# A change to a kernel

A Trainium2 kernel in raw Bass. Each change is traced through the code before it is run; then its result is given, and at the end why.

## The inputs

From the reference program:

~~~python
D_MODEL = 1024
BATCH = 1
SEQ = 512
DEPTH = 1
GRID_W = 64
CTX_LEN = 256
N_MOD = 6
DIFF_HEADS = 4
DIFF_DH = 64
DIFF_VD = 2 * DIFF_DH
ATTN_WIDTH = DIFF_HEADS * DIFF_VD
HY_WIDTH = D_MODEL - ATTN_WIDTH
HY_ORDER = 2
HY_DIRS = 2
HY_EMB_DIM = 33
HY_BANDS = (HY_EMB_DIM - 1) // 2
HY_FILTER_ORDER = 64
HY_DECAY_TARGET = 1e-2
HY_FAST_DECAY_PCT = 0.3
HY_SLOW_DECAY_PCT = 1.5
Q_COLS = DIFF_HEADS * 2 * DIFF_DH
K_COLS = Q_COLS
V_COLS = ATTN_WIDTH
HY_COLS = (HY_ORDER + 1) * HY_WIDTH
IN_COLS = Q_COLS + K_COLS + V_COLS + HY_COLS
MIX_WIDTH = ATTN_WIDTH + HY_WIDTH
D_FF = 2816
SHORT_CONV = 3
ROPE_BASE = 10000.0
QBLOCK = 128
EPS = 1e-6
F32 = jnp.float32
MEM_LEN = 256
MIX_WIDTH_2 = D_MODEL
HGRN_WIDTH = MIX_WIDTH_2 // 2
MLSTM_WIDTH = MIX_WIDTH_2 - HGRN_WIDTH
HGRN_HEADS = 4
HGRN_HEAD_DIM = HGRN_WIDTH // HGRN_HEADS
MLSTM_HEADS = 4
MLSTM_HEAD_DIM = MLSTM_WIDTH // MLSTM_HEADS
CONV_WIDTH = 5
XATTN_HEADS = 4
XATTN_HEAD_DIM = D_MODEL // XATTN_HEADS
CHUNK = 64
def setup_inputs(seed=0):
    out = dict(first_inputs(seed))
    for name, value in second_inputs(seed + 1).items():
        if name != "x":
            out[name + "_2"] = value
    return out
def setup_inputs(seed=0):
    import zlib
    import numpy as np
    out = dict(_drawn_inputs(seed))
    spreads = {}
    factors = {'norm_mix': 8.0,
     'norm_ffn': 8.0,
     'lam_q1': 8.0,
     'lam_k1': 8.0,
     'lam_q2': 3.715,
     'lam_k2': 24.747,
     'subln': 8.0,
     'hy_conv_b': 8.0,
     'hy_freq': 8.0,
     'hy_norm': 8.0,
     'ffn_conv_b': 8.0,
     'norm_xattn_2': 8.0,
     'norm_mem_2': 7.825,
     'hgrn_norm_2': 2.779,
     'mlstm_conv_b_2': 8.0,
     'mlstm_norm_2': 3.15,
     'norm_mlp_2': 6.518}
    for name, (base, spread) in spreads.items():
        noise = np.random.default_rng([zlib.crc32(name.encode()), seed]).standard_normal(out[name].shape)
        drawn = base * np.exp(spread * noise) if base else spread * noise
        out[name] = __import__('jax').numpy.asarray(drawn.astype(out[name].dtype))
    for name, factor in factors.items():
        out[name] = (out[name] * factor).astype(out[name].dtype)
    return out
~~~

## The kernel

This version passes the check below. Parts that the changes do not touch are left out, as marked.

~~~python
import math
from contextlib import ExitStack
import concourse.bass as bass
from concourse import mybir
import numpy as np
F32 = mybir.dt.float32
I32 = mybir.dt.int32
ALU = mybir.AluOpType
ACT = mybir.ActivationFunctionType
AX = mybir.AxisListType.X
P = 128
D = 1024
L = 512
CTX = 256
MEM = 256
KD = D // P
NT = L // P
HEADS = 4
DH = 64
KEYS = CTX + L
FFT = KEYS // P
# ... lines 22 to 41 left out
PCOL = {}
# ... lines 43 to 47 left out
CCOL = {}
NCON = 0
# ... lines 50 to 55 stand in the diff
EARLY_MOD_AT = {"Kim_0_0": ["mod_0"], "Kim_0_3": ["mod_1"], "Kre_1_2": ["mod_2"], "Kim_1_1": ["mod_3"]}
MOD_AT = {at: [f"mod_{4 + n}"] for n, at in enumerate(
    [("Z", 0, 1), ("y", 0, 0), ("y", 0, 1), ("y", 0, 2), ("y", 0, 3), ("Z", 1, 1), ("Z", 1, 3), ("y", 1, 0)])}
def job_plan():
# ... lines 60 to 64 left out
        spectra += [f"Kre_{o}_{m}" for m in range(HC)] + [f"Kim_{o}_{m}" for m in range(HC)] + [f"Knyq_{o}"]
    for n in spectra:
# ... lines 67 to 73 stand in the diff
            j += [f"s_{n // NT}_{n % NT}_{m}_{e}" for m in (1, 0) for e in range(2)]
        if 2 <= n < HEADS * NT + 2:
            j += [f"wt_{(n - 2) // NT}_{(n - 2) % NT}_{e}" for e in range(2)]
        if n in HY_STEPS:
            j += [f"hy_{HY_STEPS.index(n)}"]
# ... lines 79 to 97 left out
    slabs2 = ["hi", "hg", "mq", "mk", "mv", "mo"]
    hg = hgrn_groups()
    for n, kind in enumerate(slabs2):
# ... lines 101 to 139 left out
    return {n: i for i, n in enumerate(j)}
def hgrn_groups():
# ... lines 142 to 146 left out
            out.append([f"lv_{h}_{bs}" for h in hs])
        out.append([f"lv_{h}_256" for h in hs] + [f"lv_{h}_512_{n}" for h in hs for n in range(2)])
# ... lines 149 to 155 stand in the diff
        a = FFH[0] // 2 * half
        s += [("up", n, f"up_{4 * n + 3}") for n in range(a, a + FFH[half] // 2)]
        s += [("down", n, f"down_{2 * n + 1}") for n in range(4 * half, 4 * half + 4)]
    s += [(f"in2", n, f"{k}_3") for n, k in enumerate(["hq", "ff", "fb", "hi", "hg", "mq", "mk", "mv", "mo"])]
    s += [("out2", n, f"out2_{4 * n + 3}") for n in range(2)]
    s += [("xk", n, f"xk_{4 * n + 3}") for n in range(2)] + [("xv", n, f"xv_{n}_1") for n in range(2)]
    s += [("xq", n, f"xq_{4 * n + 3}") for n in range(2)]
    s += [("xo", n, f"out3_{4 * n + 3}") for n in range(2)]
# ... lines 164 to 177 stand in the diff
    n += [(f"norm_o_{h}", 1) for h in range(HEADS)]
    n += [("norm_hy", HC)]
# ... lines 180 to 187 left out
def two_blocks(nc, io, out_dram):
# ... lines 189 to 194 left out
    with ExitStack() as ctx:
# ... lines 196 to 198 left out
        def sem(name):
            if name not in sems:
                sems[name] = ctx.enter_context(nc.semaphore(name))
            return sems[name]
# ... lines 203 to 206 left out
        arena = sb("arena", [P, TILES, 512])
# ... lines 208 to 227 left out
        def parts(name, a, n):
            return nc.alloc_sbuf_tensor_at(name, [P, n, 512], R32, offset=arena_at + 4 * 512 * a)[:]
        def tile(a):
            return arena[:, a, :]
# ... lines 232 to 241 left out
        Adft = words(0, 4 * 1024).rearrange("p (t f) -> p t f", t=NT)
# ... lines 243 to 254 left out
        hc = words(52, KD * CTX).rearrange("p (k t) -> p k t", k=KD)
# ... lines 256 to 262 left out
        mix = tiles(62, 8)
        hx1 = tiles(70, 8)
# ... lines 265 to 273 left out
        abuf = [words(8 + 3 * i, 2 * KEYS).rearrange("p (m t) -> p m t", m=2) for i in range(2)]
        obuf = tile(14)
        lam_in = words(80, 4 * DH).rearrange("p (a d) -> p a d", a=4)
# ... lines 277 to 282 stand in the diff
        ff_lo, ff_hi = parts("ff_lo", 16, FFH[0]), parts("ff_hi", 32, FFH[0])
        ffa = [tile(28 + n) for n in range(4)]
        hx = tiles(0, 8)
        hx_hi = parts("hx_hi", 62, 8)
        hx_lo = []
        for a, k in ((40, 4), (78, 2), (82, 2)):
            p_ = parts(f"hx_lo_{a}", a, k)
            hx_lo += [p_[:, n, :] for n in range(k)]
        W_hi_in2 = [parts(f"weights_hi_in2_{a}", a, 8).rearrange("p a c -> p (a c)") for a in (46, 54)]
# ... lines 292 to 298 left out
        mix2 = tiles(50, 8)
# ... lines 300 to 312 left out
        mix2_lo, mix2_hi = parts("mix2_lo", 50, 8), parts("mix2_hi", 42, 8)
        memT, hm, kmem = (words(a, KD * MEM).rearrange("p (k t) -> p k t", k=KD) for a in (16, 20, 28))
        hm_lo, hm_hi = (parts(n, a, 4).rearrange("p a c -> p (a c)").rearrange("p (k t) -> p k t", k=KD)
# ... lines 316 to 320 left out
        ao_lo, ao_hi = parts("ao_lo", 24, 8), parts("ao_hi", 16, 8)
        sq_lo, sq_hi = parts("sq_lo", 16, MH), parts("sq_hi", 32, MH)
# ... lines 323 to 332 left out
        def done(eng, name):
            eng.wait_ge(psum_full, jobs[name] + 1)
# ... lines 335 to 342 left out
        def loaded(eng, name):
            eng.wait_ge(sem("ld_" + name), 16)
        w_hi, w_lo = sem("w_hi"), sem("w_lo")
        x_hi, x_lo = sem("x_hi"), sem("x_lo")
        def slab_halves(kind, n):
            words_ = FFH[n // 4] * 256 if kind == "down" else 4096
# ... lines 349 to 354 stand in the diff
        sq_list = [(name, k, n) for name, (first, n) in norms.items() for k in range(n)]
        sq_count, c_ = [], {True: 0, False: 0}
# ... lines 357 to 369 left out
        def _(sp):
            def load(dst, src, name):
                sp.dma_start(dst, src).then_inc(sem("ld_" + name), 16)
            load(par[:], io["params"], "par")
            load(tile(60)[0:33, :], io["pos"], "pos")
            load(w123[0:64, 0:192], io["hy_w123"], "w123")
            load(con[:], io["consts"], "con")
            load(xin, io["xT"].rearrange("(k p) t -> p k t", p=P), "x")
            load(w4[0:64, :], io["hy_w4"], "w4")
            load(delta, io["delta"].partition_broadcast(P), "delta")
            def slot_free(s):
                if s >= 2:
                    done(sp, slab_list[s - 2][2])
# ... lines 383 to 393 left out
            load(Adft, io["dft"].rearrange("(t p) f -> p t f", p=P), "dft")
            slab("mod", 1, io["w_mod"], 512)
            load(lam_in, io["lam"].partition_broadcast(P).rearrange("p (a d) -> p a d", a=4), "lam")
            load(ctxT, io["ctxT"].rearrange("(k p) t -> p k t", p=P), "ctx")
            load(tiles(82, 2), io["rope"].rearrange("(a p) t -> p a t", p=P), "rope")
# ... lines 399 to 403 left out
            for n in range(3):
                slab("hy", n, io["w_in"], 1536 + 512 * n)
# ... lines 406 to 457 left out
            for k in range(KD):
                sp.wait_ge(normed, first + k + 1)
                sp.dma_start(out_dram[P * k:P * k + P, :], hx[:, k, :]).then_inc(sem("stored"), 16)
            sp.wait_ge(sem("stored"), 16 * KD)
        @block.tensor
        def _(pe):
            mm = nc.tensor.matmul
# ... lines 465 to 476 left out
            def landed(kind, n):
                s = slabs[kind, n][0]
                pe.wait_ge(w_landed[s % 2], 32 * (s // 2 + 1))
                return W[:, s % 2, :].rearrange("p (k c) -> p k c", k=KD)
# ... lines 481 to 495 left out
            def product(name, w, m, rhs, width=L, kk=KD):
                ps = begin(name)
                for k in range(kk):
                    ins = mm(ps[:, 0:width], w[:, k, P * m:P * m + P], rhs[:, k, 0:width], start=k == 0, stop=k == kk - 1)
                end(ins)
            def split_slab(kind, n):
                pe.wait_ge(w_lo, 2 * split_no[kind, n] + 2)
                s, _, end_ = slab_halves(kind, n)[1]
                k = end_ // 256 if kind == "down" else KD
                return [w[:, 0:end_].rearrange("p (k c) -> p k c", k=k) for w in (high(kind, n), W_lo[:, s, :])]
            def mm3(ps, lh, ll, rh, rl, start, stop):
                mm(ps, lh, rh, start=start, stop=False)
                mm(ps, lh, rl, start=False, stop=False)
                return mm(ps, ll, rh, start=False, stop=stop)
            seen_parts = [0]
            def operand(name, k):
                if name == "ao":
                    evicted(pe, f"xo_{k // 2}_{k % 2}")
                    return
                n = operand_no[name, k] + 1 - (KD if name == "mlp" else 0)
                if n > seen_parts[0]:
                    seen_parts[0] = n
                    pe.wait_ge(x_lo, n)
            def split_product(name, w, m, op, x2, width=L, order=range(KD)):
                ps = begin(name)
                c = slice(P * m, P * m + P)
                for n, k in enumerate(order):
                    operand(op, k)
                    ins = mm3(ps[:, 0:width], w[0][:, k, c], w[1][:, k, c], x2[0][:, k, 0:width], x2[1][:, k, 0:width],
                              n == 0, n == KD - 1)
                end(ins)
# ... lines 527 to 539 left out
            def first_products(kind, op, x2, width=L, middle=None, at=KD):
                w = split_slab(kind, 0)
                hi, lo = (lambda k, m, w_=w_: w_[:, k, P * m:P * m + P] for w_ in w)
                together([open_bank(f"{kind}_{m}") for m in range(4)], hi, lo, x2,
                         lambda k: pe.wait_ge(x_hi, operand_no[op, k] + 1), lambda k: operand(op, k), end, middle, at, width)
            def modulation(s):
                pe.wait_ge(sem("mod_summed"), s + 1)
                ps = begin(f"mod_{s}")
                for c in range(conditions(s)):
                    for m in range(4):
                        ins = mm(ps[:, 2 * m + c:2 * m + c + 1], mod_sums(s)[c][:, P * m:P * m + P], ones[:, 0:1], start=True, stop=True)
                end(ins)
            pe.wait_ge(sem("ones_ready"), 1)
            loaded(pe, "pos")
            loaded(pe, "w123")
            ps = begin("h1")
            end(mm(ps[0:64, :], w123[0:33, 0:64], posT[0:33, :], start=True, stop=True))
            for n in (1, 2):
                pe.wait_ge(sem("sin_done"), n)
                ps = begin(f"h{n + 1}")
                end(mm(ps[0:64, :], w123[0:64, 64 * n:64 * n + 64], hT[n - 1][0:64, :], start=True, stop=True))
            norm_sum("norm_x")
            pe.wait_ge(sem("sin_done"), 3)
            loaded(pe, "w4")
            for o in range(2):
                for t in range(NT):
                    for d in range(2):
                        ps = begin(f"h4_{o}_{t}_{d}")
                        end(mm(ps[:], hT[2][0:64, P * t:P * t + P], w4[0:64, 512 * (2 * o + d):512 * (2 * o + d) + 512],
                               start=True, stop=True))
            loaded(pe, "dft")
            for o in range(2):
# ... lines 572 to 575 left out
                for c, src in (("Kre", Psum_f[o]), ("Kim", Diff_f[o])):
                    for m in range(HC):
                        ps = begin(f"{c}_{o}_{m}")
                        f0 = (512 if c == "Kim" else 0) + P * m
                        for t in range(NT):
                            ins = mm(ps[:], Adft[:, t, f0:f0 + P], src[:, t, :], start=t == 0, stop=t == NT - 1)
# ... lines 582 to 584 left out
                for t in range(NT):
                    ins = mm(ps[0:1, :], Adft[:, t, 512:513], Psum_f[o][:, t, :], start=t == 0, stop=t == NT - 1)
                end(ins)
            norm_sum("norm_ctx", CTX)
            w = landed("k", 0)
            loaded(pe, "con")
            banks = [open_bank(f"k_{m}") for m in range(HEADS)]
            for k in range(KD):
                pe.wait_ge(sem("shifted"), k + 1)
                for m, ps in enumerate(banks):
                    ins = mm(ps[:], w[:, k, P * m:P * m + P], hx1[:, k, :], start=k == 0, stop=k == KD - 1)
                    if k == KD - 1:
                        end(ins)
            pe.wait_ge(sem("shifted"), 2 * KD)
            for m in range(HEADS):
                product(f"kc_{m}", w, m, hc, CTX)
            def rotate(c):
                for m in range(HEADS):
                    evicted(pe, f"{c}_{m}")
# ... lines 604 to 619 stand in the diff
                for n in range(2):
                    ps = begin(f"wt_{h}_{t}_{n}")
# ... lines 622 to 626 left out
            for m in range(HEADS):
                evicted(pe, f"kc_{m}")
            for n in range(HEADS * NT + 3):
                if n < HEADS * NT:
                    h, t = divmod(n, NT)
                    for m in (1, 0):
                        for e in range(2):
                            ps = begin(f"s_{h}_{t}_{m}_{e}")
                            end(mm(ps[:, 0:384], qT[64 * m:64 * m + 64, h, P * t:P * t + P],
                                   kall[64 * m:64 * m + 64, h, 384 * e:384 * e + 384], start=True, stop=True))
                if 2 <= n < HEADS * NT + 2:
# ... lines 638 to 643 stand in the diff
                if n >= 2 and (n - 2) % NT == NT - 1:
                    h = (n - 2) // NT
# ... lines 646 to 648 left out
                    for t in range(FFT):
                        evicted(pe, f"v_{t}")
                    ps = begin(f"o_{h}")
                    for j in range(FFT):
                        ins = mm(ps[:], vall[:, j, P * h:P * h + P], wT[j // 3][:, j % 3, :], start=j == 0, stop=j == FFT - 1)
# ... lines 654 to 656 left out
            for o in range(2):
                for c in range(HC):
                    if o == 0:
                        evicted(pe, f"hy_{c}")
                    else:
                        pe.wait_ge(sem("z_done"), c + 1)
                for t in range(NT):
                    ps = begin(f"zt_{o}_{t}")
                    for c in range(HC):
                        ins = nc.tensor.transpose(ps[:, P * c:P * c + P], u[:, c, P * t:P * t + P], ident)
# ... lines 667 to 672 stand in the diff
                        for t in range(NT):
                            ins = mm(ps[:], Adft[:, t, f0 + P * m:f0 + P * m + P], zt[:, t, :], start=t == 0, stop=t == NT - 1)
# ... lines 675 to 677 left out
                loaded(pe, "idft")
                for c in range(HC):
                    ps = begin(f"y_{o}_{c}")
                    for n, f in enumerate([0, 4, 1, 5, 2, 6, 3, 7]):
                        pe.wait_ge(sem("y_ready"), 8 * o + n + 1)
                        ins = mm(ps[:], Y[:, f, P * c:P * c + P], Bdft[:, f, :], start=n == 0, stop=n == 7)
# ... lines 684 to 689 left out
            first_products("out", "mix", (mix_hi, mix_lo), middle=lambda: norm_sum("norm_hy"), at=4)
            w = split_slab("out", 1)
            for m in range(4):
                split_product(f"out_{4 + m}", w, m, "mix", (mix_hi, mix_lo))
            norm_sum("norm_ffn")
            def up_jobs(half, u_, i, first=False):
                n0 = FFH[0] // 2 * half
                s, j0 = slabs["up", n0][0] + u_, jobs[f"up_{4 * n0}"]
                pe.wait_ge(w_lo, 2 * (split_no["up", n0] + u_ + 1) + 4 * i)
                wh, wl = (w[:, s % 2, :].rearrange("p (k a c) -> p k a c", k=KD, a=2) for w in (W_hi, W_lo))
                if u_ == 0:
# ... lines 701 to 703 left out
                    hi, lo = (lambda k, m, w_=w_: w_[:, k, m % 2, P * (m // 2):P * (m // 2) + P] for w_ in (wh, wl))
                    together([PS[n % 8] for n in js], hi, lo, (xn_hi, xn_lo), lambda k: pe.wait_ge(x_hi, operand_no["ffn", k] + 1),
                             lambda k: pe.wait_ge(x_lo, operand_no["ffn", k] + 1), lambda ins: ins.then_inc(psum_full, 1))
                    return
                for c in range(2):
                    for a in range(2):
                        n = j0 + 4 * u_ + 2 * c + a
                        pe.wait_ge(psum_free[n % 8], n // 8 + i)
                        for k in range(KD):
                            ins = mm3(PS[n % 8][:], wh[:, k, a, P * c:P * c + P], wl[:, k, a, P * c:P * c + P],
                                      xn_hi[:, k, :], xn_lo[:, k, :], k == 0, k == KD - 1)
                        ins.then_inc(psum_full, 1)
            def second_half_product(kind, n, kk, hi, lo, ready):
                w = split_slab(kind, n)
                for c in range(2):
                    ps = begin(f"{kind}_{2 * n + c}")
                    for k in range(kk):
                        if n % 4 == 0 and c == 0:
                            ready(k)
                        ins = mm3(ps[:], w[0][:, k, P * c:P * c + P], w[1][:, k, P * c:P * c + P], hi[:, k, :], lo[:, k, :],
                                  k == 0, k == kk - 1)
                    end(ins)
            for half in range(2):
# ... lines 727 to 733 left out
                for n in range(4 * half, 4 * half + 4):
                    second_half_product("down", n, FFH[half], ff_hi, ff_lo,
# ... lines 736 to 742 left out
            for k in range(KD):
                pe.wait_ge(x_hi, operand_no["hx", k] + 1)
# ... lines 745 to 833 left out
            for h in range(HEADS):
# ... lines 835 to 843 left out
                for d, c in enumerate("fb"):
                    order = range(NT) if d == 0 else range(NT - 1, -1, -1)
                    for kind in ("num", "den"):
                        ps = begin(f"{kind}_{h}_{c}")
                        for n, j in enumerate(order):
# ... lines 849 to 852 left out
                            lo, hi = (P * j, L) if d == 0 else (0, P * j + P)
                            lhs = Vm[:, j, P * h:P * h + P] if kind == "num" else ones[:]
# ... lines 855 to 922 left out
            with pe.Fori(0, MQ) as q:
                for n in range(4):
# ... lines 925 to 928 left out
                    if n == 0:
                        for j in js:
                            pe.wait_ge(psum_free[j % 8], j // 8 + 2 * q)
                        hi, lo = (lambda k, m, w_=w_: w_[:, k, P * m:P * m + P] for w_ in (wh, wl))
                        together([PS[j % 8] for j in js], hi, lo, (xn_hi, xn_lo), lambda k: pe.wait_ge(x_hi, operand_no["mlp", k] + 1),
                                 lambda k: pe.wait_ge(x_lo, operand_no["mlp", k] + 1 - KD), lambda ins: ins.then_inc(psum_full, 1))
# ... lines 935 to 948 left out
        def _(act):
# ... lines 950 to 955 left out
            def split_w(kind, n):
                s = slabs[kind, n][0]
                act.wait_ge(w_landed[s % 2], 32 * (s // 2 + 1))
                for s_, a, b in slab_halves(kind, n):
                    A(high(kind, n)[:, a:b], W[:, s_, a:b], ACT.Copy).then_inc(w_hi, 1)
            def split_x(dst, src, bias=None):
                f = ACT.Copy if bias is None else ACT.Identity
                A(dst, src, f, **({} if bias is None else {"bias": bias})).then_inc(x_hi, 1)
            def norm_squares(name, src, width=L, before=None):
# ... lines 965 to 968 left out
                for k in range(n):
                    i = first + k
                    if i >= 2:
                        pname, pk, pn = sq_list[i - 2]
                        if pk == pn - 1:
                            done(act, pname)
# ... lines 975 to 993 left out
            def shift(name, chunk, which, dst):
                first, n = norms[name]
                for k in range(KD):
                    act.wait_ge(normed, first + k + 1)
                    A(dst(k), dst(k), ACT.Identity, bias=mod[:, 8 * chunk + k, which:which + 1]).then_inc(sem("shifted"), 1)
            loaded(act, "par")
            act.wait_ge(sem("ones_ready"), 1)
            A(silu[:].rearrange("p k c -> p (k c)"), pc("cc", 0, 16), ACT.Silu).then_inc(sem("silu_ready"), 1)
            for n in range(3):
                if n == 2:
                    loaded(act, "x")
# ... lines 1005 to 1009 left out
            loaded(act, "delta")
            loaded(act, "con")
# ... lines 1012 to 1032 left out
            A(lam[:, 0:2], lam[:, 0:2], ACT.Exp).then_inc(sem("lam_exp"), 1)
            loaded(act, "ctx")
            norm_squares("norm_ctx", lambda k: ctxT[:, k, :], CTX)
# ... lines 1036 to 1041 stand in the diff
                    if n:
                        act.wait_ge(sem("rope_done"), m + 1)
                    free(A(raw[:, m, :], ps[:], ACT.Copy), f"{c}_{m}")
# ... lines 1045 to 1052 stand in the diff
                ps = full(act, f"hy_{m}")
                A(u[:, m, :], ps[:], ACT.Identity, scale=pc("hy_conv_w", 12 + m), bias=pc("hy_conv_b", m)).then_inc(sem("hy_mid"), 1)
            def weights_out(h, t):
                for n in range(2):
                    if h:
                        done(act, f"o_{h - 1}")
                    copy(wT[n][:, :, P * t:P * t + P], f"wt_{h}_{t}_{n}",
# ... lines 1060 to 1065 stand in the diff
                st = stat[:, n % 2, :]
                for m in (1, 0):
                    if m == 0 and n >= 2:
                        done(act, f"wt_{(n - 2) // NT}_{(n - 2) % NT}_1")
# ... lines 1070 to 1089 left out
            for o in range(2):
                for t in range(NT):
                    if o:
                        done(act, "Zim_0_3")
                    copy(zt[:, t, :], f"zt_{o}_{t}", PS[jobs[f"zt_{o}_{t}"] % 8][:])
                if o == 0:
                    for h in range(HEADS):
                        act.wait_ge(normed, sum(norms[f"norm_o_{h}"]))
                        split_x(mix_hi[:, h, :], mix[:, h, :])
            done(act, "Zim_1_3")
            split_w("out", 0)
            norm_stat("norm_hy", lambda k: u[:, k, :], features=HW, before=lambda k: act.wait_ge(sem("z_done"), HC + k + 1))
            first, n = norms["norm_hy"]
            for k in range(n):
                act.wait_ge(normed, first + k + 1)
                split_x(mix_hi[:, 4 + k, :], mix[:, 4 + k, :])
            split_w("out", 1)
            split_w("up", 0)
            norm_stat("norm_ffn", lambda k: x[:, k, :], before=lambda k: evicted(act, f"out_{k}"))
            first, n = norms["norm_ffn"]
            for k in range(n):
                act.wait_ge(normed, first + k + 1)
                split_x(xn_hi[:, k, :], xn[:, k, :], mod[:, 24 + k, 0:1])
            def gelu_tiles(half, i, u_, following):
# ... lines 1114 to 1116 left out
                if following is None:
                    s = slabs["up", n0][0] + u_ + 1
# ... lines 1119 to 1121 left out
                elif following:
                    split_w(*following)
# ... lines 1124 to 1148 left out
                    gelu_tiles(half, 2, u_, None if u_ < last - 1 else ("down", 4 * half))
# ... lines 1150 to 1224 left out
            for n, kind in enumerate(["hi", "hg", "mq", "mk", "mv", "mo"]):
# ... lines 1226 to 1234 left out
                if kind in ("mq", "mk"):
                    if kind == "mq":
                        for m in range(HC):
                            evicted(act, f"hg_{m}")
                            A(mix2[:, m, :], mix2[:, m, :], ACT.Silu).then_inc(sem("gate_ready"), 1)
# ... lines 1240 to 1273 left out
            def decay(h, d, c):
# ... lines 1275 to 1290 left out
                for n, j in enumerate(order[:-1]):
                    lo, hi = (P * j + P, L) if d == 0 else (0, P * j)
# ... lines 1293 to 1301 left out
            for h in range(HEADS):
                for d, c in enumerate("fb"):
                    decay(h, d, c)
                if h == 0:
                    for m in range(HC):
                        evicted(act, f"mo_{m}")
                        A(mix2[:, 4 + m, :], mix2[:, 4 + m, :], ACT.Sigmoid).then_inc(sem("gate_ready"), 1)
# ... lines 1309 to 1413 left out
        def _(dve):
# ... lines 1415 to 1429 left out
            def split_w(kind, n):
                no = split_no[kind, n]
                for i, (s, a, b) in enumerate(slab_halves(kind, n)):
                    dve.wait_ge(w_hi, 2 * no + i + 1)
                    V.tensor_tensor(W_lo[:, s, a:b], W[:, s, a:b], high(kind, n)[:, a:b].bitcast(F32), ALU.subtract).then_inc(w_lo, 1)
            def split_x(name, k, lo, value, hi, shift=None):
                dve.wait_ge(x_hi, operand_no[name, k] + 1)
                if shift is None:
                    ins = V.tensor_tensor(lo, value, hi.bitcast(F32), ALU.subtract)
                else:
                    ins = V.scalar_tensor_tensor(lo, value, shift, hi.bitcast(F32), ALU.add, ALU.subtract)
                return ins.then_inc(x_lo, 1)
# ... lines 1442 to 1460 left out
            def mod_products(s):
                n = slabs["mod", s][0]
                dve.wait_ge(w_landed[n % 2], 32 * (n // 2 + 1))
                if s >= 2:
                    done(dve, f"mod_{s - 2}")
                w = W[:, n % 2, :].rearrange("p (k c) -> p k c", k=KD)
                accs = mod_sums(s)
                for k in range(KD):
                    for c, acc in enumerate(accs):
# ... lines 1470 to 1472 left out
                        else:
                            ins = V.scalar_tensor_tensor(acc, w[:, k, :], g, acc, ALU.mult, ALU.add)
# ... lines 1475 to 1479 left out
            def mod_column(s):
# ... lines 1481 to 1483 left out
                free(V.tensor_tensor(mod[:, 4 * s:4 * s + 4, 0:n], ps[:, 0:8].rearrange("p (m c) -> p m c", c=2)[:, :, 0:n], b, ALU.add), f"mod_{s}")
            for n in range(3):
                sine_argument(n)
            for o in range(2):
                for t in range(NT):
# ... lines 1489 to 1502 left out
                    V.tensor_tensor(pf, pf, hb, ALU.add).then_inc(sem("filter_ready"), 1)
                    dve.wait_ge(sem("filter_ready"), NT * o + t + 1)
            loaded(dve, "lam")
            link(V.tensor_tensor(lam_prod, lam_in[:, 0:4:2, :], lam_in[:, 1:4:2, :], ALU.mult))
            V.tensor_reduce(lam[:, 0:2], lam_prod, AX, ALU.add).then_inc(sem("lam_sum"), 1)
# ... lines 1508 to 1516 left out
            link(V.scalar_tensor_tensor(gain_x[:], mod[:, 8:16, 0], 1.0, pc("norm_mix", 0, 8), ALU.add, ALU.mult))
            link(V.scalar_tensor_tensor(gain_c[:], mod[:, 8:16, 1], 1.0, pc("norm_mix", 0, 8), ALU.add, ALU.mult))
            normalise("norm_x", lambda k: xin[:, k, :], lambda k: gain_x[:, k:k + 1], lambda k: hx1[:, k, :])
            done(dve, "Knyq_1")
            normalise("norm_ctx", lambda k: ctxT[:, k, :], lambda k: gain_c[:, k:k + 1], lambda k: hc[:, k, :], CTX)
            dve.wait_ge(sem("lam_exp"), 1)
            link(V.tensor_tensor(lam[:, 3:4], lam[:, 1:2], lam[:, 0:1], ALU.subtract))
# ... lines 1524 to 1529 stand in the diff
                    V.tensor_tensor(rot_a[:, m, :], raw[:, m, :], cos, ALU.mult).then_inc(sem("rope_a"), 1)
                    ps = full(dve, f"{c}rot_{m}")
                    free(V.tensor_tensor(rot_b[:, m, :], ps[:], sin, ALU.mult), f"{c}rot_{m}")
                    dve.wait_ge(sem("rope_a"), n + m + 1)
# ... lines 1534 to 1540 stand in the diff
                dve.wait_ge(sem("hy_mid"), m + 1)
                ps = full(dve, f"hy_{m}")
                w = [pc("hy_conv_w", 12 * i + m) for i in (0, 2)]
                link(V.scalar_tensor_tensor(u[:, m, 1:L], ps[:, 0:L - 1], w[0], u[:, m, 1:L], ALU.mult, ALU.add))
                free(V.scalar_tensor_tensor(u[:, m, 0:L - 1], ps[:, 1:L], w[1], u[:, m, 0:L - 1], ALU.mult, ALU.add), f"hy_{m}")
            def combine(h, t):
# ... lines 1547 to 1551 left out
                link(V.tensor_tensor(st[:, 12:14], st[:, 8:12:2], st[:, 9:12:2], ALU.add))
# ... lines 1553 to 1556 left out
                V.scalar_tensor_tensor(w, abuf[n % 2][:, 1, :], st[:, 14:15], w, ALU.mult, ALU.add).then_inc(sem("w_ready"), 1)
# ... lines 1558 to 1569 left out
            def head_norm(h):
                normalise(f"norm_o_{h}", lambda k: obuf, lambda k: subln[:], lambda k: mix[:, h, :])
            def head_split(h):
                split_x("mix", h, mix_lo[:, h, :], mix[:, h, :], mix_hi[:, h, :])
# ... lines 1574 to 1583 left out
            for m in range(3 * HC):
                evicted(dve, f"hy_{m}")
            dve.wait_ge(sem("kim0"), 2)
            for o in range(2):
                if o:
                    done(dve, "y_0_3")
                mod_products(4 if o == 0 else 9)
                for m in range(HC):
# ... lines 1592 to 1608 left out
                    V.tensor_tensor(Y[:, 4 + m, :], Y[:, 4 + m, :], hyt[1], ALU.add).then_inc(sem("y_ready"), 1)
# ... lines 1610 to 1646 left out
            def gate_tiles(half, i, u_, following):
# ... lines 1648 to 1658 left out
                for n in (2 * u_, 2 * u_ + 1):
# ... lines 1660 to 1666 left out
                    V.scalar_tensor_tensor(f[:, 1:L], PS[ja % 8][:, 0:L - 1], w(0), f[:, 1:L], ALU.mult, ALU.add).then_inc(sem("ff_tap"), 1)
                    dve.wait_ge(sem("ff_tap"), t0 + n + 1 + 4 * i)
                    V.scalar_tensor_tensor(f[:, 0:L - 1], PS[ja % 8][:, 1:L], w(2 * FK), f[:, 0:L - 1], ALU.mult, ALU.add).then_inc(psum_free[ja % 8], 1)
# ... lines 1670 to 1672 left out
                for n in (2 * u_, 2 * u_ + 1):
                    f = ffa[n % 4]
                    dve.wait_ge(sem("ff_hi"), t0 + n + 1 + 4 * i)
                    lo, hi = (v[:, bass.ds(n + 4 * i, 1), :].rearrange("p a t -> p (a t)") if dyn else v[:, n + 4 * i, :]
                              for v in (ff_lo, ff_hi))
                    V.tensor_tensor(lo, f, hi.bitcast(F32), ALU.subtract).then_inc(sem("ff_lo"), 1)
# ... lines 1679 to 1696 left out
                    gate_tiles(half, 2, u_, None if u_ < last - 1 else ("down", 4 * half))
# ... lines 1698 to 1709 left out
            for d, (lf, kk, C) in enumerate(((lff, kf, Fc), (lfb, kb, Gc))):
                for m in range(HC):
# ... lines 1712 to 1717 left out
                    V.tensor_tensor_scan(C[:, c], reset, lf[:, c], 0.0, ALU.mult, ALU.add).then_inc(sem("lf_ready"), 1)
# ... lines 1719 to 1753 left out
            def exponents(hp, lev):
# ... lines 1755 to 1758 left out
                if lev == 0:
                    c = slice(1024 * hp, 1024 * hp + 1024)
                    V.tensor_tensor(A_, kf[:, c], kb[:, c], ALU.add).then_inc(sem("A_ready"), 1)
# ... lines 1762 to 1798 left out
            def projection_out(kind, m):
# ... lines 1800 to 1803 left out
                if kind in ("mq", "mk"):
# ... lines 1805 to 1810 left out
                    for i in (0, 1, 3, 4):
                        s_ = i - 2
                        lo, hi = max(0, -s_), L - max(0, s_)
# ... lines 1814 to 1817 left out
            def head_out(h):
# ... lines 1819 to 1822 left out
                V.tensor_tensor(mix2[:, h, :], b, mix2[:, h, :], ALU.mult).then_inc(normed, 1)
# ... lines 1824 to 1857 left out
            V.tensor_tensor(m_g[0:64, :], m_F[0:64, :], m_R[0:64, :], ALU.add).then_inc(sem("gate_m"), 1)
# ... lines 1859 to 1865 left out
            def head_scores(h, d, c):
                if h:
                    done(dve, f"den_{h - 1}_{c}")
                for n, j in enumerate(range(NT) if d == 0 else range(NT - 1, -1, -1)):
                    lo, hi = (P * j, L) if d == 0 else (0, P * j + P)
# ... lines 1871 to 1894 left out
            def lstm_out(h):
# ... lines 1896 to 1898 left out
                V.tensor_tensor(mix2[:, 4 + h, :], m_h, mix2[:, 4 + h, :], ALU.mult).then_inc(normed, 1)
                dve.wait_ge(normed, sum(norms[f"norm_mo_{h}"]))
            for h in range(HEADS):
# ... lines 1902 to 1907 left out
                V.tensor_tensor(m_h, m_h, m_t, ALU.add).then_inc(sem("mh_ready"), 1)
# ... lines 1909 to 1939 left out
            def heads_low(h):
                for e in range(2):
                    ps = full(dve, f"xo_{h}_{e}")
                    k = 2 * h + e
                    dve.wait_ge(x_hi, operand_no["ao", k] + 1)
# ... lines 1945 to 1953 left out
            for n in range(XH * NT):
# ... lines 1955 to 1962 left out
                if n in (XO_SPLIT_0, XO_SPLIT_1):
                    split_w("xo", int(n == XO_SPLIT_1))
            heads_low(XH - 1)
            residual("out3", [0, 1, 2, 3, 4, 5])
            split_w("mup", 0)
# ... lines 1968 to 1971 left out
            for k in range(KD):
                split_x("mlp", k, xn_lo[:, k, :], xn[:, k, :], xn_hi[:, k, :])
            s0, j0, w0 = slabs["mup", 0][0], jobs["mup_0"], split_no["mup", 0]
            def mlp_part(q, last):
                for n in range(4):
# ... lines 1977 to 1979 left out
                    if not (last and n == 3):
                        s = s0 + n + 1
                        for e, (a, b) in enumerate(((0, 2048), (2048, 4096))):
# ... lines 1983 to 1996 left out
            def part_out(q, m):
                j = j0 + MH + m
                dve.wait_ge(psum_full, j + 1 + 16 * q)
                V.tensor_tensor(x[:, m, :], PS[j % 8][:], x[:, m, :], ALU.add).then_inc(psum_free[j % 8], 1)
# ... lines 2001 to 2005 left out
            normalise("norm_fin", lambda k: x[:, k, :], lambda k: pc("norm_final_2", k), lambda k: hx[:, k, :])
        @block.gpsimd
        def _(pool):
            G = nc.gpsimd
            G.memset(eps[:], EPS)
            G.memset(ones[:], 1.0).then_inc(sem("ones_ready"), 1)
            def load(dst, src, name):
                pool.dma_start(dst, src).then_inc(sem("ld_" + name), 16)
            def add_squares(name, width=L):
                first, n = norms[name]
                acc = tile(norm_acc[name])[:, 0:width]
                for k in range(1, n - 1):
                    i = first + k
                    pool.wait_ge(sq_ready, i + 1)
# ... lines 2020 to 2025 stand in the diff
            def split_half(kind, n, e):
                s, a, b = slab_halves(kind, n)[e]
                pool.wait_ge(w_hi, 2 * split_no[kind, n] + e + 1)
                G.tensor_tensor(W_lo[:, s, a:b], W[:, s, a:b], W_hi[:, s, a:b].bitcast(F32), ALU.subtract).then_inc(w_lo, 1)
            for e in range(2):
                split_half("out", 0, e)
            done(pool, "y_1_3")
            load(x, io["xT"].rearrange("(k p) t -> p k t", p=P), "x2")
            add_squares("norm_hy")
            add_squares("norm_ffn")
            for m in range(KD):
                done(pool, f"out_{m}")
            G.memset(wgate, 0.0).then_inc(sem("wgate_zero"), 1)
# ... lines 2039 to 2044 left out
            done(pool, "ff_3")
            load(masks_f, io["masks"].rearrange("p (n t) -> p n t", t=P), "masks")
            done(pool, "fb_3")
            load(tiles(82, 2), io["bias_rows"].partition_broadcast(P).rearrange("p (a t) -> p a t", a=2), "bias_rows")
# ... lines 2049 to 2051 left out
            for hp, lev in steps:
                n = steps.index((hp, lev))
                q_ = q2[:, 1024 * hp:1024 * hp + 1024]
                B_ = AB[n % 2][1]
                if lev == 0:
                    G.tensor_copy(pool_note[:], eps[:]).then_inc(sem("B_ready"), 1)
                else:
                    pool.wait_ge(sem("decay_B"), n - hp)
                    G.tensor_tensor(B_, B_, q_, ALU.mult).then_inc(sem("B_ready"), 1)
            done(pool, "ho_3")
            load(tri, io["tri"].rearrange("p (d t) -> p d t", d=2), "tri")
            loaded(pool, "tri")
            for h in range(HEADS):
                for d in range(2):
                    for n, j in enumerate(range(NT) if d == 0 else range(NT - 1, -1, -1)):
# ... lines 2067 to 2070 left out
                        G.tensor_tensor(mD["fb"[d]][n][:, P * j:P * j + P], m_diag[d][:, P * n:P * n + P], tri[:, d, :],
                                        ALU.mult).then_inc(sem("D_masked"), 1)
                if h >= 2:
                    split_half("out2", 0, h - 2)
            done(pool, "norm_mo_3")
            load(memT, io["memT"].rearrange("(k p) t -> p k t", p=P), "mem")
# ... lines 2077 to 2082 left out
def shape_constants():
# ... lines 2084 to 2116 left out
    dft = np.concatenate([np.cos(arg), im], axis=1).astype(f32)
# ... lines 2118 to 2123 left out
def kernel(**inputs):
# ... lines 2125 to 2128 left out
    def put(name, cols, rows=P):
        lo, hi = PCOL[name]
# ... lines 2131 to 2140 left out
    lo = PCOL["gate_b"][0]
# ... lines 2142 to 2158 left out
    io = {n: nc.dram_tensor("in_" + n, v.shape, mybir.dt.from_np(v.dtype), kind="ExternalInput").ap() for n, v in arrays.items()}
# ... lines 2160 to 2163 left out
~~~

## The check

Each version is built for the chip and then run in the instruction-level simulator with its race detector on. The run must end, and the outputs must be finite and agree with the reference within bounds. A version can fail by a data race, a semaphore race, a deadlock, NaN or inf, wrong values, a read of memory that it has not written, or a refusal by the build. The simulator fills memory that was never written with NaN and refuses most reads of bytes that still belong to an earlier tile.

## Change 1, to the kernel above

~~~diff
--- before.py
+++ after.py
@@ -50,6 +50,7 @@
 for _n, _w in CONSTS:
     CCOL[_n] = (NCON, NCON + _w)
     NCON += _w
+V_ORDER = [2, 3, 4, 5, 0, 1]
 HY_STEPS = [n for n in range(HEADS * NT) if n % NT != 2]
 XQ_STEPS = [3, 5, 8, 10]
 XO_SPLIT_0, XO_SPLIT_1 = 6, 15
@@ -67,7 +68,7 @@
         j += [n] + EARLY_MOD_AT.get(n, [])
     j += ["norm_ctx"]
     j += [f"k_{m}" for m in range(HEADS)] + [f"kc_{m}" for m in range(HEADS)] + [f"krot_{m}" for m in range(HEADS)]
-    j += [f"v_{t}" for t in range(FFT)]
+    j += [f"v_{t}" for t in V_ORDER]
     j += [f"q_{m}" for m in range(HEADS)] + [f"qrot_{m}" for m in range(HEADS)]
     for n in range(HEADS * NT + 3):
         if n < HEADS * NT:
@@ -149,7 +150,7 @@
     return out
 def slab_plan():
     s = [(f"mod", n, f"mod_{n}") for n in range(4)]
-    s += [("k", 0, "kc_3"), ("v", 0, "v_5"), ("q", 0, "q_3")] + [("hy", n, f"hy_{4 * n + 3}") for n in range(3)]
+    s += [("k", 0, "kc_3"), ("v", 0, f"v_{V_ORDER[-1]}"), ("q", 0, "q_3")] + [("hy", n, f"hy_{4 * n + 3}") for n in range(3)]
     s += [("mod", n, f"mod_{n}") for n in range(4, 12)]
     s += [("out", n, f"out_{4 * n + 3}") for n in range(2)]
     for half in range(2):
@@ -164,14 +165,14 @@
     for q in range(MQ):
         s += [(kind, n, f"{kind}_{4 * n + 3}") for kind in ("mup", "mdown") for n in (2 * q, 2 * q + 1)]
     return {(k, n): (i, last) for i, (k, n, last) in enumerate(s)}, [x for x in s]
-SPLIT_KINDS = ("out", "up", "down", "out2", "xk", "xv", "xq", "xo", "mup", "mdown")
+SPLIT_KINDS = ("v", "q", "out", "up", "down", "out2", "xk", "xv", "xq", "xo", "mup", "mdown")
 FB_SPLIT = 1
 IN2_SPLIT = 3
 def split_plan(slab_list):
     return {k: i for i, k in enumerate([(k, n) for k, n, _ in slab_list
                                         if k in SPLIT_KINDS or (k == "in2" and n < IN2_SPLIT)])}
 def operand_plan():
-    rest = [(n, k) for n in ("mix", "ffn", "hx", "mix2", "mem", "xa", "ao", "mlp") for k in range(KD)]
+    rest = [(n, k) for n in ("hx1", "hc", "mix", "ffn", "hx", "mix2", "mem", "xa", "ao", "mlp") for k in range(KD)]
     return {k: i for i, k in enumerate(rest)}
 def norm_plan():
     n = [("norm_x", KD), ("norm_ctx", KD)]
@@ -277,6 +278,11 @@
         lam_prod = words(81, 2 * DH).rearrange("p (a d) -> p a d", a=2)
         x = tiles(70, 8)
         W_hi = parts("weights_hi", 0, 16).rearrange("p (s a) c -> p s (a c)", s=2)
+        W_hi_in = {"v": parts("weights_hi_v", 0, 8).rearrange("p a c -> p (a c)"),
+                   "q": parts("weights_hi_q", 62, 8).rearrange("p a c -> p (a c)")}
+        hx1_lo, hx1_hi = parts("hx1_lo", 70, 8), parts("hx1_hi", 8, 8)
+        hc_lo, hc_hi = (parts(n, a, 4).rearrange("p a c -> p (a c)").rearrange("p (k t) -> p k t", k=KD)
+                        for n, a in (("hc_lo", 52), ("hc_hi", 78)))
         mix_lo, mix_hi = parts("mix_lo", 62, 8), parts("mix_hi", 46, 8)
         xn, xn_lo, xn_hi = tiles(48, 8), parts("xn_lo", 48, 8), parts("xn_hi", 58, 8)
         xq_in, xq_lo, xq_hi = tiles(58, 8), parts("xq_lo", 58, 8), parts("xq_hi", 48, 8)
@@ -349,6 +355,8 @@
             s = slabs[kind, n][0] % 2
             return [(s, 0, words_ // 2), (s, words_ // 2, words_)]
         def high(kind, n):
+            if kind in W_hi_in:
+                return W_hi_in[kind]
             return W_hi_in2[n % 2] if kind == "in2" else W_hi[:, slabs[kind, n][0] % 2, :]
         norm_acc = {"norm_hy": 60, "norm_ffn": 80, "norm_mid": 80, "norm_mem": 83, "norm_xa": 83, "norm_mlp": 83, "norm_fin": 83}
         norm_names = list(norms)
@@ -604,16 +612,17 @@
                     ps = begin(f"{c}rot_{m}")
                     end(mm(ps[:], cc("swap"), raw[:, m, :], start=True, stop=True))
             rotate("k")
-            w = landed("v", 0)
-            for t in range(FFT):
+            w = split_slab("v", 0)
+            for t in V_ORDER:
                 ps = begin(f"v_{t}")
+                op, hi, lo, a = ("hc", hc_hi, hc_lo, P * t) if t < 2 else ("hx1", hx1_hi, hx1_lo, P * (t - 2))
                 for k in range(KD):
-                    lhs = hc[:, k, P * t:P * t + P] if t < 2 else hx1[:, k, P * (t - 2):P * (t - 2) + P]
-                    ins = mm(ps[:], lhs, w[:, k, :], start=k == 0, stop=k == KD - 1)
+                    operand(op, k)
+                    ins = mm3(ps[:], hi[:, k, a:a + P], lo[:, k, a:a + P], w[0][:, k, :], w[1][:, k, :], k == 0, k == KD - 1)
                 end(ins)
-            w = landed("q", 0)
+            w = split_slab("q", 0)
             for m in range(HEADS):
-                product(f"q_{m}", w, m, hx1)
+                split_product(f"q_{m}", w, m, "hx1", (hx1_hi, hx1_lo))
             rotate("q")
             def weights_T(h, t):
                 pe.wait_ge(sem("w_ready"), NT * h + t + 1)
@@ -638,6 +647,8 @@
                     weights_T(*divmod(n - 2, NT))
                 if n in HY_STEPS:
                     m = HY_STEPS.index(n)
+                    if m == 0:
+                        pe.wait_ge(sem("hx1_whole"), KD)
                     if m % 4 == 0:
                         w_hy = landed("hy", m // 4)
                     product(f"hy_{m}", w_hy, m % 4, hx1)
@@ -667,6 +678,7 @@
                     end(ins)
                 for t in range(NT):
                     evicted(pe, f"zt_{o}_{t}")
+                loaded(pe, "dft_again")
                 for m in range(HC):
                     for c, f0 in (("Zre", 0), ("Zim", 512)):
                         ps = begin(f"{c}_{o}_{m}")
@@ -1036,6 +1048,11 @@
             shift("norm_x", 0, 0, lambda k: hx1[:, k, :])
             norm_factor("norm_ctx", CTX)
             shift("norm_ctx", 0, 1, lambda k: hc[:, k, :])
+            split_w("v", 0)
+            for n, (hi, whole) in enumerate(((hx1_hi, hx1), (hc_hi, hc))):
+                for k in range(KD):
+                    act.wait_ge(sem("shifted"), KD * n + k + 1)
+                    split_x(hi[:, k, :], whole[:, k, :])
             def heads_out(c, n):
                 for m in range(HEADS):
                     ps = full(act, f"{c}_{m}")
@@ -1045,8 +1062,10 @@
             heads_out("k", 0)
             for m in range(HEADS):
                 copy(kall[:, m, 0:CTX], f"kc_{m}", PS[jobs[f"kc_{m}"] % 8][:, 0:CTX])
-            for t in range(FFT):
+            for n, t in enumerate(V_ORDER):
                 copy(vall[:, t, :], f"v_{t}", PS[jobs[f"v_{t}"] % 8][:])
+                if n == 1:
+                    split_w("q", 0)
             heads_out("q", 1)
             act.wait_ge(sem("rope_done"), 2 * HEADS)
             def hyena_mid(m):
@@ -1060,6 +1079,8 @@
                          PS[jobs[f"wt_{h}_{t}_{n}"] % 8][:, 0:384].rearrange("p (j t) -> p j t", j=3))
             def attention_exp(n):
                 h, t = divmod(n, NT)
+                if n == 0:
+                    act.wait_ge(sem("hx1_whole"), KD)
                 act.wait_ge(sem("smax"), n + 1)
                 if n >= 2:
                     act.wait_ge(sem("w_ready"), n - 1)
@@ -1524,6 +1545,10 @@
             link(V.tensor_scalar(lam[:, 2:3], lam[:, 3:4], -LAM_INIT, None, ALU.add))
             link(V.tensor_scalar(subln[:], pc("subln"), 1.0 - LAM_INIT, None, ALU.mult))
             loaded(dve, "rope")
+            split_w("v", 0)
+            done(dve, f"k_{HEADS - 1}")
+            for k in range(KD):
+                split_x("hx1", k, hx1_lo[:, k, :], hx1[:, k, :], hx1_hi[:, k, :])
             def rope(c, dst, n):
                 for m in range(HEADS):
                     evicted(dve, f"{c}_{m}")
@@ -1534,7 +1559,11 @@
                     evicted(dve, f"{c}rot_{m}")
                     V.tensor_tensor(dst(m), rot_a[:, m, :], rot_b[:, m, :], ALU.add).then_inc(sem("rope_done"), 1)
             rope("k", lambda m: kall[:, m, CTX:KEYS], 0)
-            done(dve, "v_5")
+            done(dve, f"kc_{HEADS - 1}")
+            for k in range(KD):
+                split_x("hc", k, hc_lo[:, k, :], hc[:, k, :], hc_hi[:, k, :])
+            split_w("q", 0)
+            done(dve, f"v_{V_ORDER[-1]}")
             dve.wait_ge(sem("rope_done"), HEADS)
             rope("q", lambda m: qT[:, m, :], HEADS)
             def hyena_taps(m):
@@ -2020,6 +2049,10 @@
                     if k > 1:
                         pool.wait_ge(sq_added, sq_count[i] - 1)
                     G.tensor_tensor(acc, acc, sq[i % 2][:, 0:width], ALU.add).then_inc(sq_added, 1)
+            done(pool, f"q_{HEADS - 1}")
+            for k in range(KD):
+                G.tensor_tensor(hx1[:, k, :], hx1_lo[:, k, :].bitcast(F32), hx1_hi[:, k, :].bitcast(F32), ALU.add).then_inc(sem("hx1_whole"), 1)
+            load(Adft, io["dft"].rearrange("(t p) f -> p t f", p=P), "dft_again")
             done(pool, "o_3")
             pool.wait_ge(normed, sum(norms["norm_o_3"]))
             load(Bdft, io["idft"].rearrange("(f p) t -> p f t", p=P), "idft")
~~~

### Trace

1. Hunks in order.
   - `V_ORDER = [2, 3, 4, 5, 0, 1]`; the `v_` jobs and the v slab's last job follow it.
   - `SPLIT_KINDS` gains v and q in front; `operand_plan` gains hx1 and hc in front (16 entries).
   - New views: v high at tiles 0-7, q high at 62-69, hx1_lo 70-77, hx1_hi 8-15, hc_lo 52-55, hc_hi 78-81. `high()` returns the new v and q views.
   - PE: v and q become three-product split matmuls; new waits on `hx1_whole` and `ld_dft_again`.
   - ACT: high parts of v, hx1, hc, then q after the second v copy; `attention_exp(0)` waits for `hx1_whole`.
   - DVE: low parts of v, hx1, hc, q; the wait moves from `v_5` to the last of `V_ORDER`.
   - Pool: waits for `q_3`, rebuilds hx1 in place, reloads Adft.

2. Counts on `w_hi` and `w_lo`. Split numbers become v 0, q 1, out 2. ACT issues v, q, out in that order, two increments each. DVE waits 1, 2 for v and 3, 4 for q. PE waits `w_lo` at 2 and at 4. Pool's `split_half("out", 0, e)` waits `w_hi` at 5 and 6, and ACT reaches those increments after `done(act, "Zim_1_3")`. Could Pool's `w_lo` increments stand in for DVE's q ones? PE has to pass 4 before q, hence before Zim_1_3, so no. Later waits use `split_no` and shift with it.

3. Counts on `x_hi` and `x_lo`. ACT increments hx1 as 1-8, hc as 9-16; DVE's `x_lo` takes the same order. PE's `operand("hx1", 0..7)` waits 1..8 during v_2, `operand("hc", k)` waits 9..16 during v_0, and q finds `seen_parts` at 16. The first mix entry is now 17 on both sides. The `mlp` offset of KD compensates for ao, which does not increment `x_lo`, and is unaffected.

4. Is v high over Adft too early? Adft is 4096 words, tiles 0-7, read by PE through `Knyq_1`. ACT reaches `split_w("v", 0)` after `shift("norm_ctx", ...)`, which waits on `normed`; DVE produces those counts after `done(dve, "Knyq_1")`. Closed. The slab is s = 5, slot 1, so ACT waits `w_landed[1]` at 96, the third landing in that slot.

5. Is Adft whole again before the Z products? Pool waits `q_3`, whose job count covers every v job, so v high has been read by PE; DVE's read of it precedes the `w_lo` on which PE waited. The reload increments its own semaphore by 16 and PE has `loaded(pe, "dft_again")` ahead of the Zre and Zim loop. The Trainium skill's DMA page says that the full 16 means all data landed. That closes it.

6. In-place low parts. `split_x("hx1", ...)` writes 70-77 where hx1 lies. Readers of the whole values: ACT's high copy (DVE waits `x_hi` per k) and PE's k products (`done(dve, "k_3")`). kc reads hc, and DVE waits `done(dve, "kc_3")` before hc's low part. The q product, formerly a reader of whole hx1, now reads the split pair. The hy products do need the whole: PE waits `hx1_whole` at 8 before hy_0, and later hy steps follow in order.

7. Pool's rebuild adds hx1_lo and hx1_hi, both SBUF, into hx1 at the identical addresses of lo. PE has finished both halves at `q_3`, and PE itself waited for their writers. No PSUM operand is involved, so GpSimd's bar on PSUM does not apply. The sum returns hx1 to within rounding of the low part.

8. hx1_hi at 8-15 against abuf (8-13) and obuf (14). The first abuf writer is ACT's `attention_exp(0)`, which now waits `hx1_whole` at 8 first, when Pool's last read is over. `combine` and the obuf writer come downstream of the exps. Earlier tenants of 8-15 are in left-out lines; anything used for the filter spectra is finished by step 4's chain.

9. hc_hi at 78-81 covers lam_in (80) and lam_prod (81). DVE's reduce gives `lam_sum`, ACT's Exp precedes its ctx norm, and the hc_hi writes come later still; the wait on `lam_sum` itself is left out. Rope at 82-83 is untouched. q high at 62-69 covers mix, first written by `head_norm` after attention, hence after q_3. Its previous tenant is not printed, and neither are the places of raw, rot_a, kall and vall.

10. Can the order deadlock? Number k_0 as 0: k 0-3, kc 4-7, krot 8-11, v_2 to v_5 12-15, v_0 and v_1 16-17. By offset modulo eight, v_2 needs kc_0's bank, freed by ACT after `heads_out("k", 0)`; v_0 needs krot_0's, freed by DVE in `rope("k")`. DVE runs v low, hx1 low, rope k, hc low, q low. hx1 low needs only `k_3` and ACT's splits. Rope k needs krot, which PE issues before v. hc low needs kc_3. q low needs `w_hi` at 4.

11. ACT reaches `split_w("q", 0)` after copying v_2 and v_3, which need only hx1 parts. The q slab (s = 6) waits for slab 4's `kc_3`, already past. PE's v_0 waits for hc low, which DVE issues before its own q wait. So no cycle closes. Slab hy 0 (s = 7) waits for slab 5's last job, now `v_1`, the true last under the new order.

12. Does the reorder break a waiter? `done(dve, "v_5")` became `V_ORDER[-1]` = v_1. PE's attention waits `evicted(pe, f"v_{t}")` for all six. A left-out `v_5` wait cannot be judged here.

13. Shapes. v: stationary `hi[:, k, a:a+P]` is 128 wide, moving `w[0][:, k, :]` 512, one bank; a runs 0, 128 for hc and 0..384 for hx1. q: 128 by 512. High views hold 4096 words, matching `slab_halves`' 0-2048-4096. All three products accumulate with start only at k = 0 and stop only at k = 7.

14. Weighing. Every printed access has an ordering line. The riskiest is Pool's read of hx1_hi against the abuf writes, closed by `act.wait_ge(sem("hx1_whole"), KD)`; second is Adft's loss, closed by `loaded(pe, "dft_again")`. The remaining risk is an unprinted tenant of 62-69 or 78-81. The forecast is a pass.

Verdict before the run: it passes the check (chance of passing: 73 in 100).

### Result

The version passed the check.

## Why change 1 passed

A near version read memory that it had not written, or went out of bounds:

~~~text
RuntimeError: Attempt to read data for sbuf tensor arena (id: 8) accessed memory that's potentially conflicting with
  - hx1_lo_53 (line 230, 
~~~

From that version to this one:

~~~diff
--- before.py
+++ after.py
@@ -2052,5 +2052,5 @@
             done(pool, f"q_{HEADS - 1}")
             for k in range(KD):
-                G.tensor_tensor(hx1[:, k, :], hx1[:, k, :], tile(8 + k), ALU.add).then_inc(sem("hx1_whole"), 1)
+                G.tensor_tensor(hx1[:, k, :], hx1_lo[:, k, :].bitcast(F32), hx1_hi[:, k, :].bitcast(F32), ALU.add).then_inc(sem("hx1_whole"), 1)
             load(Adft, io["dft"].rearrange("(t p) f -> p t f", p=P), "dft_again")
             done(pool, "o_3")
~~~

The place most easily broken is Pool's rebuild of hx1, since the bytes at tiles 70-77 were last written under the view `hx1_lo` by DVE's `split_x("hx1", ...)`, and those at 8-15 under `hx1_hi` by ACT. The line that keeps it right is `G.tensor_tensor(hx1[:, k, :], hx1_lo[:, k, :].bitcast(F32), hx1_hi[:, k, :].bitcast(F32), ALU.add)`: each operand is read through the name that wrote it, and the output hands tiles 70-77 back to `hx1` before the hy products read them.

The near version read `hx1[:, k, :]` and `tile(8 + k)`, both views of `arena`, at the same addresses. Its message, "Attempt to read data for sbuf tensor arena (id: 8) accessed memory that's potentially conflicting with - hx1_lo_53", names the first of these: a read as arena of bytes that belong to hx1_lo. The rule is the check's refusal of a read of bytes that still belong to an earlier tile, and the message shows that it goes by tensor name.

Order in time is a separate matter, kept by `done(pool, f"q_{HEADS - 1}")` before the rebuild and by the two `hx1_whole` waits after it. On a chip the near version would read the same bytes; not run.

The trace in hindsight. The forecast was right, but the line separating this version from the failing one was touched only lightly. Step 7 comes nearest: it has Pool adding hx1_lo and hx1_hi into hx1, yet checks addresses, order and engine, and never says that the operands must be read under the names that wrote them. Step 14 ranks the abuf overlap as riskiest; that line does close that overlap. Steps 8, 9 and 12 rested partly on left-out lines, namely earlier tenants of 8-15, 62-69 and 78-81, the places of raw, rot_a, kall and vall, the `lam_sum` wait and a possible `v_5` wait; the pass settles these for the simulator only.

To carry over. When a change splits a buffer in place and later rebuilds it, check that each read names the view that last wrote those bytes, besides checking the waits: here an arena view of the same addresses was refused.
